# A change to a kernel

A Trainium2 kernel in raw Bass. Each change is traced through the code before it is run; then its result is given, and at the end why.

## The inputs

From the reference program:

~~~python
D_MODEL = 1024
BATCH = 1
SEQ = 512
DEPTH = 2
EPS = 1e-6
ROPE_THETA = 500000.0
Q_BLOCK = 128
D_FF = 2816
NEG_BIG = -1e30
FORCE_SCORE = 1e9
A_HEADS = 6
A_Q_RANK = 192
A_KV_RANK = 128
A_NOPE = 64
A_ROPE = 32
A_V = 64
B_HEADS = 6
B_KV_GROUPS = 2
B_HPG = B_HEADS // B_KV_GROUPS
B_DH = 64
B_ROT = B_DH // 4
CMP_LEN = 32
CMP_STRIDE = 16
SLC_LEN = 64
SLC_TOPN = 16
WINDOW = 512
C_HEADS = 4
C_DH = 32
C_ROT = C_DH // 4
MIX_WIDTH = A_HEADS * A_V + B_HEADS * B_DH + C_HEADS * 2 * C_DH
A_COLS = A_Q_RANK + A_KV_RANK + A_ROPE
B_COLS = B_HEADS * B_DH + 6 * B_KV_GROUPS * B_DH + 3 * B_HEADS
C_COLS = 3 * C_HEADS * 2 * C_DH
IN_COLS = A_COLS + B_COLS + C_COLS
DEPTH_2 = 1
D_MIX = D_MODEL
ATTN_HEAD_DIM = 64
ATTN_HEADS = (D_MIX // 2) // ATTN_HEAD_DIM
ATTN_WIDTH = ATTN_HEADS * ATTN_HEAD_DIM
DILATED_PATTERNS = ((128, 1), (512, 4), (2048, 16))
ALIBI_MAX_BIAS = 8.0
HGRN_KEY_DIM = 128
HGRN_VAL_DIM = 128
HGRN_HEADS = (D_MIX - ATTN_WIDTH) // HGRN_VAL_DIM
def setup_inputs(seed=0):
    out = dict(first_inputs(seed))
    for name, value in second_inputs(seed + 1).items():
        if name != "x":
            out[name + "_2"] = value
    return out
def setup_inputs(seed=0):
    import zlib
    import numpy as np
    out = dict(_drawn_inputs(seed))
    spreads = {}
    factors = {'ffn1_norm': 3.199,
     'mla_q_norm': 8.0,
     'mla_kv_norm': 5.676,
     'nsa_pe_k': 7.491,
     'diff_lk2': 2.71,
     'diff_sub_norm': 3.958,
     'ffn2_norm': 3.801,
     'norm1_w_2': 3.356,
     'attn_q_norm_w_2': 7.552,
     'attn_k_norm_w_2': 8.0,
     'hgrn_lb_fwd_2': 7.317,
     'hgrn_lb_bwd_2': 8.0,
     'hgrn_out_norm_w_2': 5.171,
     'norm2_w_2': 4.223}
    for name, (base, spread) in spreads.items():
        noise = np.random.default_rng([zlib.crc32(name.encode()), seed]).standard_normal(out[name].shape)
        drawn = base * np.exp(spread * noise) if base else spread * noise
        out[name] = jnp.asarray(drawn.astype(out[name].dtype))
    for name, factor in factors.items():
        out[name] = (out[name] * factor).astype(out[name].dtype)
    return out
~~~

## The kernel

This version passes the check below. Parts that the changes do not touch are left out, as marked.

~~~python
import math
import numpy as np
import concourse.bass as bass
from concourse import mybir
F32 = mybir.dt.float32
F32R = mybir.dt.float32r
BF16 = mybir.dt.bfloat16
I32 = mybir.dt.int32
ALU = mybir.AluOpType
ACT = mybir.ActivationFunctionType
AX = mybir.AxisListType
P = 128
D = 1024
T = 512
LAYERS = 2
KC = D // P
NT = T // P
D_FF = 2816
FFN_ITEMS = D_FF // P
# ... lines 20 to 42 left out
SLOTS = 4
# ... lines 44 to 46 left out
MIX_ITEMS = 12
MLA_ITEM, CMP_ITEM, OUT_ITEM = 3, 4, 9
SECOND_ITEMS = 16
FEATURE_ITEMS, TOKEN_ITEMS = 7, 6
SECOND_OUT = FEATURE_ITEMS + TOKEN_ITEMS
FFN_TRIPS = FFN_ITEMS // SLOTS - 1
# ... lines 53 to 84 left out
    for at, period, first, half in ((C_RA, P, 64, 16), (C_RB, 64, 0, 8), (C_RC, 32, 0, 4)):
# ... lines 86 to 90 left out
        last = np.arange(N_CMP) * CMP_STRIDE + CMP_LEN - 1
        c[:, C_CMP + i * N_CMP:C_CMP + (i + 1) * N_CMP] = np.where(last[None] <= (i * P + p)[:, None], 0, NEG)
    c[:, C_ROWM] = p >= CMP_LEN - 1
    for n, (period, first, rot) in enumerate(((P, 64, A_ROPE), (64, 0, B_ROT), (32, 0, C_ROT))):
# ... lines 95 to 114 left out
        self.at, self.own, self.reg, self.rate, self.mark = {}, {}, None, {}, {}
# ... lines 116 to 120 left out
    def next(self, sem, n=1, lag=0):
        self.at[sem.name] = self.at.get(sem.name, 0) + n
        return self.value(sem, self.at[sem.name] - lag)
    def skip(self, sem, n=1):
        self.at[sem.name] = self.at.get(sem.name, 0) + n
# ... lines 126 to 140 left out
def program(nc, ffn_w, mix_w, second_w, moe_w, x_in, pos_in, cols_in, rows_in, const_in, const2_in, out):
# ... lines 142 to 169 left out
    banks = nc.alloc_psum_tensor("banks", [P, 8 * T], F32).ap().rearrange("p (b n) -> p b n", b=8)
    bank = [banks[:, b] for b in range(8)]
# ... lines 172 to 177 left out
    w_in = [new(f"w_in{s}") for s in range(SLOTS)]
# ... lines 179 to 182 left out
    x_high, x_low, x_squared, x_summed = new("x_high", "x_low", "x_squared", "x_summed")
# ... lines 184 to 190 left out
    up_ready, silu_ready, gu_ready, down_ready, down_used = new("up_ready", "silu_ready", "gu_ready", "down_ready", "down_used")
# ... lines 192 to 194 left out
    piece_high, piece_split = new("piece_high", "piece_split")
    prod_ready, taken_act, taken_dve = new("prod_ready", "taken_act", "taken_dve")
# ... lines 197 to 202 left out
    scores_ready, max_ready, probs_ready = new("scores_ready", "max_ready", "probs_ready")
    den_ready, scaled_ready, pT_ready, pT_copied = new("den_ready", "scaled_ready", "pT_ready", "pT_copied")
    pv_ready, o_high, o_done, attended = new("pv_ready", "o_high", "o_done", "attended")
# ... lines 206 to 232 left out
    THIRDS_HI = rounded("thirds_hi", "prob", 0, 6 * T).rearrange("p (b n) -> p b n", b=3)
# ... lines 234 to 248 left out
    OUT_HI = [rounded(f"out_hi{n}", "mix", at, D).rearrange("p (k n) -> p k n", k=KC) for n, at in enumerate((7680, 10752, 11776))]
# ... lines 250 to 253 left out
    TURN, VALUES = 3, 4
# ... lines 255 to 265 left out
    AT = view(16384, T, a=NT)
# ... lines 267 to 276 left out
    AO = [table[:, 0:768].rearrange("p (i n) -> p i n", i=6), table[:, 768:1536].rearrange("p (i n) -> p i n", i=6)]
# ... lines 278 to 282 left out
    TOKENS_HI = [rounded("token_cols0", "mix", 16384, 4 * T), rounded("token_cols1", "prob", 0, 4 * T)]
# ... lines 284 to 309 left out
    def job(terms, p0, rows_, n, dst, scale=None, need=(), free=0, add=False, piece=None):
        return dict(terms=terms, p0=p0, rows=rows_, n=n, dst=dst, scale=scale, need=need, free=free, add=add, piece=piece)
    FRESH_HI = rounded("fresh_hi", "mix", 14336, 4096).rearrange("p (b n) -> p b n", b=2)
    def piece(item, at, width, c0, n, jobs, fresh=2, turns=2):
        cut = lambda a: a[:, item % SLOTS, 0:KC * width].rearrange("p (k n) -> p k n", k=KC)[:, :, c0:c0 + n]
        hi = FRESH_HI[:, 1 - at % 2] if at < fresh else (PIECE_HI[:, 0], PIECE_HI[:, 1], FRESH_HI[:, 1])[(at - 2) % turns]
        hi = hi[:, 0:KC * n].rearrange("p (k n) -> p k n", k=KC)
        lo = cut(ring_lo)
# ... lines 318 to 334 left out
    def pieces(plan, width, item, at, fresh=2, turns=2):
# ... lines 336 to 344 left out
    def mixer_jobs(b):
        r = []
        def feature(item, c0, m, dst, scale=None):
# ... lines 348 to 350 left out
            lo = cut(ring_lo)
# ... lines 352 to 382 left out
    def project_out(b, hi=MIXED_HI, lo=MIXED_LO):
        r, at = [], 0
        for n, width in enumerate((384, 384, 256)):
            plan = [(c, min(256, width - c), feats([(P * j, P, x[:, 3 * n + c // P + j], 0, None) for j in range(min(2, (width - c) // P))],
                                                   hi, lo, add=True)) for c in range(0, width, 256)]
# ... lines 388 to 390 left out
    def mixed_out(b):
        r = []
        for q in range(KC):
            item, c0, width = b + q // 3, P * (q % 3), 384 if q < 6 else 256
            cut = lambda a: a[:, item % SLOTS, 0:KC * width].rearrange("p (k n) -> p k n", k=KC)[:, :, c0:c0 + P]
            hi, lo = OUT_HI[q % 3], cut(ring_lo)
            r.append(job([t for k in range(KC) for t in in_parts(hi[:, k], lo[:, k], MIXED_HI[:, k, :], MIXED_LO[:, k, :])], 0, P, T, x[:, q],
                         add=True, free=int(q in (2, 5, 7)), piece=dict(item=item, first=c0 == 0, raw=cut(ring), hi=hi, lo=lo)))
        return r
    SECOND_FEATURES = [X[:, j] for X in (QD, KD, ZF, ZB, HQ) for j in range(4)]
    SECOND_TOKENS = [V[:, :, c:c + 256] for V in (GG, VI, VD) for c in (0, 256)]
    FEATURES = len(SECOND_FEATURES)
    def second_jobs(b):
        r = []
        for f, dst in enumerate(SECOND_FEATURES):
            item, c0, width = b + f // 3, P * (f % 3), 384 if f < 18 else 256
            cut = lambda a: a[:, item % SLOTS, 0:KC * width].rearrange("p (k n) -> p k n", k=KC)[:, :, c0:c0 + P]
            hi, lo = THIRDS_HI[:, f % 3][:, 0:D].rearrange("p (k n) -> p k n", k=KC), cut(ring_lo)
            r.append(job([t for k in range(KC) for t in in_parts(hi[:, k], lo[:, k], h_hi[:, k, :], h_lo[:, k, :])], 0, P, T, dst,
                         free=int(f % 3 == 2 or f == FEATURES - 1), piece=dict(item=item, first=c0 == 0, raw=cut(ring), hi=hi, lo=lo)))
        for n, dst in enumerate(SECOND_TOKENS):
            item = b + FEATURE_ITEMS + n
            cut = lambda a: a[:, item % SLOTS, 0:KC * 256].rearrange("p (k n) -> p k n", k=KC)
            hi, lo = TOKENS_HI[n % 2].rearrange("p (k n) -> p k n", k=KC), cut(ring_lo)
# ... lines 415 to 419 left out
    def two(sides, to, first=True, last=True, gate=(None, None), bias=None):
        return dict(tiles=[t for t, _ in sides], vs=[v for _, v in sides], to=to, first=first, last=last, gate=gate, bias=bias, at=0)
    def in_order(pairs):
        at = -1
# ... lines 424 to 430 left out
    def mixer_pairs():
        r = []
        for n in range(C_HEADS // 2):
            for comp in range(2):
                sides = []
                for m in (2 * n, 2 * n + 1):
                    s = slice(64 * (m % 2) + 32 * comp, 64 * (m % 2) + 32 * comp + 32)
                    sides.append(causal(QC[s, n], KCc[s, n], lambda j, m=m: VC[:, j, 64 * m:64 * m + 64]))
                r.append(two(sides, 6 + n, comp == 0, comp == 1, ([LAM[:, 3:4]] * NT,) * 2 if comp else (None, None)))
        for j in range(B_HPG):
            gates = lambda w: [[GATE[:, i, 3 * (g * B_HPG + j) + w:3 * (g * B_HPG + j) + w + 1] for i in range(NT)] for g in range(B_GROUPS)]
            half = [slice(64 * g, 64 * g + 64) for g in range(B_GROUPS)]
            r.append(two([([dict(q=QB[s, j, i * P:(i + 1) * P], k=KCMP[s, :], n=N_CMP, mask=(cmp16(i), 0), blocks=1, rows=N_CMP)
                            for i in range(NT)], [VCMP[0:N_CMP, g, :]]) for g, s in enumerate(half)], 3 + j, True, False, gates(0)))
            for w in (1, 2):
                r.append(two([causal(QB[s, j], KB[s, 1 + w], lambda t, g=g, w=w: VB[:, t, 128 * (w - 1) + 64 * g:128 * (w - 1) + 64 * g + 64])
                              for g, s in enumerate(half)], 3 + j, False, w == 2, gates(w)))
        for n in range(A_HEADS // 2):
            r.append(two([causal(QA[0:96, m], KA[0:96, m], lambda j, m=m: VA[:, j, 64 * m:64 * m + 64]) for m in (2 * n, 2 * n + 1)], n))
        return in_order(r)
# ... lines 451 to 460 left out
    def turned_keys(slot):
        return ring[:, slot % SLOTS, :].rearrange("p (b e n) -> p b e n", b=3, e=2)
    def pairs_done(pairs, a, lag):
        n = a - lag - VALUES
        done = n >= 0 and n % NT == NT - 1 and n // NT < len(pairs)
        return pairs[n // NT] if done and pairs[n // NT]["last"] else None
    def normed_pairs(pairs, a, lag):
# ... lines 468 to 473 stand in the diff
    def mla_groups(l):
        a = COL_MLAQ + 2 * l
        return [dict(src=[(CQ[:, 0], sq[:, 0]), (CQ[0:64, 1], sq[0:64, 1])], gain=[col(a), col(a + 1, slice(0, 64))], rms=QUERY_RMS, width=A_QR),
# ... lines 477 to 491 left out
    def meet(e, c, own):
        e.drain().then_inc(met[own], c.one(met[own]))
        for s in met.values():
            e.wait_ge(s, c.own[met[own].name])
    PAIRS = [[(1, 0), (2, 1), (3, 2), (2, 0), (3, 1), (3, 0)], [(0, 1), (1, 2), (2, 3), (0, 2), (1, 3), (0, 3)]]
# ... lines 497 to 534 left out
    def _(sp):
# ... lines 536 to 539 left out
        def load_loop(n, src, trips):
            with sp.Fori(1, 1 + trips) as i:
                for r in range(SLOTS):
                    done, v = released[n + r]
# ... lines 544 to 591 left out
    def _(pool):
# ... lines 593 to 595 left out
        def mixer_inputs(b):
            pieces_ = [j["piece"] for j in mixer_jobs(b) if j["piece"]]
            turns, done = turned_pairs(), c.at.get(rope_done.name, 0)
            def low(*list_):
                for n in list_:
                    q = pieces_[n]
                    pool.wait_ge(piece_high, c.next(piece_high))
                    pool.wait_ge(cos_done, c.made(cos_done))
                    pool.tensor_tensor(q["lo"], q["raw"], q["hi"].bitcast(F32), ALU.subtract).then_inc(piece_split, 1)
# ... lines 605 to 640 left out
        def gemm(jobs, parts):
            for n, q in enumerate([j["piece"] for j in jobs if j["piece"]]):
                if n == 1:
                    parts()
                pool.wait_ge(piece_high, c.next(piece_high))
                pool.tensor_tensor(q["lo"], q["raw"], q["hi"].bitcast(F32), ALU.subtract).then_inc(piece_split, 1)
        def transposed(raw, hi, lo):
# ... lines 648 to 661 stand in the diff
            w, s = ring[:, (base + n) % SLOTS, 0:2048], W_UP[:, n % 2]
            pool.wait_ge(w_high, c.next(w_high))
            pool.tensor_tensor(s[:, 1], w, s[:, 0].bitcast(F32), ALU.subtract).then_inc(up_split, 1)
        def down_low(base, n):
            w, s = ring[:, (base + n) % SLOTS, 2048:3072], W_DOWN[:, n % 2]
            pool.wait_ge(w_high, c.next(w_high))
            pool.tensor_tensor(s[:, 1], w, s[:, 0].bitcast(F32), ALU.subtract).then_inc(down_split, 1)
        def ffn_start(base):
            up_low(base, 0)
# ... lines 671 to 683 stand in the diff
        def ffn(base):
            for n in range(SLOTS):
                up_low(base, n + 2)
                down_low(base, n + 1)
            with pool.Fori(0, FFN_TRIPS) as i:
# ... lines 689 to 693 left out
            for n in range(SLOTS * (FFN_TRIPS + 1), FFN_ITEMS - 1):
                if n + 2 < FFN_ITEMS:
                    up_low(base, n + 2)
                down_low(base, n + 1)
        for l in range(LAYERS):
            b = l * per_layer
            ffn_start(b)
# ... lines 701 to 707 stand in the diff
        for n, q in enumerate([j["piece"] for j in second_jobs(base_second) if j["piece"]]):
            pool.wait_ge(piece_high, c.next(piece_high))
            pool.tensor_tensor(q["lo"], q["raw"], q["hi"].bitcast(F32), ALU.subtract).then_inc(piece_split, 1)
        pool.wait_ge(second_in, 16)
        meet(pool, c, "pool")
        attention(dilated_pairs())
        meet(pool, c, "pool")
        def total_less_cum():
            for d in range(2):
                pool.wait_ge(scan_ready, c.next(scan_ready))
                pool.wait_ge(decay_ready, c.next(decay_ready, 0))
                pool.tensor_tensor(pair(DD[d][:, 0], NT), BC[d][:, :, P:P + 1].to_broadcast([P, NT, P]),
                                   cum(d), ALU.subtract).then_inc(diff_ready, 1)
        total_less_cum()
        for m in range(H_HEADS):
# ... lines 723 to 725 left out
            for n, w in enumerate(LEVELS):
                for d in range(2):
# ... lines 728 to 732 left out
                    pool.tensor_tensor(DD[d][:, n % 2].rearrange("p (i j w) -> p i j w", i=NT, w=2 * w), v,
                                       v[:, :, :, r:r + 1].to_broadcast([P, NT, 64 // w, 2 * w]), ALU.subtract).then_inc(diff_ready, 1)
# ... lines 735 to 747 left out
    def _(act):
        c = Count()
        def arrived(n):
            act.wait_ge(w_in[n % SLOTS], c.next(w_in[n % SLOTS], 16))
        def up_high(base, n):
            arrived(base + n)
            act.activation(W_UP[:, n % 2, 0], ring[:, (base + n) % SLOTS, 0:2048], ACT.Copy).then_inc(w_high, 1)
        def down_high(base, n):
            act.wait_ge(down_ready, c.next(down_ready, KC, lag=2 * KC))
            act.activation(W_DOWN[:, n % 2, 0], ring[:, (base + n) % SLOTS, 2048:3072], ACT.Copy).then_inc(w_high, 1)
# ... lines 758 to 766 left out
        def x_part(k, gain, hi, after=None):
# ... lines 768 to 771 left out
            act.activation(hi[:, k], x[:, k], ACT.Copy, scale=col(gain + k)).then_inc(x_high, 1)
        def x_square(k):
            if k > 2:
                act.wait_ge(x_summed, c.at.get(x_summed.name, 0) + max(k - 3, 1))
            act.activation(SQUARES[k % 3], x[:, k], ACT.Square).then_inc(x_squared, 1)
            if k == KC - 1:
                c.skip(x_summed, KC - 1)
        def x_root():
            act.wait_ge(mean_ready, c.next(mean_ready))
# ... lines 781 to 791 stand in the diff
            lows = [j["piece"] for j in mixed_out(b)]
            done = c.at.get(prod_ready.name, 0)
            def high(n):
# ... lines 795 to 815 stand in the diff
            todo = [j["piece"] for j in jobs if j["piece"]]
            def high():
                if todo:
                    q = todo.pop(0)
                    if q["first"]:
                        arrived(q["item"])
                    act.wait_ge(prod_ready, c.next(prod_ready, 0))
                    act.activation(q["hi"], q["raw"], ACT.Copy).then_inc(piece_high, 1)
            return high
        def gemm(jobs, high=None, ahead=False):
            for n, j in enumerate(jobs):
# ... lines 827 to 835 left out
                act.wait_ge(prod_ready, c.next(prod_ready))
                act.activation(j["dst"], bank[n % 4][j["p0"]:j["p0"] + j["rows"], 0:j["n"]], ACT.Copy,
                               scale=j["scale"] or 1.0).then_inc(taken_act, 1)
        def transposed(dst, high=None):
# ... lines 840 to 845 left out
        def project_mixed(jobs):
            high = highs(jobs)
# ... lines 848 to 853 left out
        def ffn(base):
# ... lines 855 to 857 left out
            def next_up_high(n):
                act.wait_ge(up_ready, c.next(up_ready))
# ... lines 860 to 870 left out
            with act.Fori(0, FFN_TRIPS) as i:
                c.loop(i, {gate_scaled: SLOTS, up_ready: SLOTS, down_ready: SLOTS * KC, **{s: 16 for s in w_in}})
                for r in range(SLOTS):
                    silu(r)
                    next_up_high(r + 2)
                    down_high(base, r + 1)
                c.looped(FFN_TRIPS)
            for n in range(SLOTS * (FFN_TRIPS + 1), FFN_ITEMS):
                silu(n)
                if n + 2 < FFN_ITEMS:
                    next_up_high(n + 2)
                else:
# ... lines 883 to 894 stand in the diff
                        n, by = u["tiles"][e][i]["n"], 2 * (a % 4) + e
                        src = PROBS[:, a % 4, e, 0:n] if u["bias"] is not None else SCORES[a % 2][:, e, 0:n]
                        act.activation(PROBS[:, a % 4, e, 0:n], src, ACT.Exp, bias=NM[:, 2 * (a % 2) + e:2 * (a % 2) + e + 1],
                                       accum_out=DEN[:, by:by + 1]).then_inc(probs_ready, 1)
                t = a - TURN
                if 0 <= t < steps and pairs[t // NT]["bias"] is not None:
                    act.wait_ge(pT_ready, turns + 2 * t + 2)
                    act.wait_ge(pv_ready, max(sums + t - 2, 0))
                    act.activation(PT[:, t % 3], banks[:, 2:4], ACT.Copy).then_inc(pT_copied, 1)
                u = pairs_done(pairs, a, 1)
                if u:
                    act.wait_ge(pv_ready, sums + NT * (pairs.index(u) + 1))
                    o = bank[4 + u["at"] % 2]
                    if u["bias"] is not None:
                        act.activation(h[:, u["to"]], o, ACT.Copy).then_inc(o_done, 1)
                    elif u["to"] >= 6:
                        act.wait_ge(o_raw, c.next(o_raw))
                        act.activation(QC[:, u["to"] - 6], KCc[:, u["to"] - 6], ACT.Square).then_inc(o_squared, 1)
                    else:
                        act.activation(MIXED_HI[:, u["to"]], o, ACT.Copy).then_inc(o_high, 1)
                if normed_pairs(pairs, a, 5):
                    act.wait_ge(o_mean, c.next(o_mean))
                    act.activation(rms, rms, ACT.Sqrt).then_inc(o_root, 1)
                u = normed_pairs(pairs, a, 7)
                if u:
                    act.wait_ge(o_normed, c.next(o_normed))
                    act.activation(MIXED_HI[:, u["to"]], KCc[:, u["to"] - 6], ACT.Copy).then_inc(o_high, 1)
            c.skip(pT_ready, 2 * steps)
            c.skip(pv_ready, steps)
        def mixer_inputs(l, b):
            jobs = mixer_jobs(b)
            pieces_ = [(n, j["piece"]) for n, j in enumerate(jobs) if j["piece"]]
            done, other, turned_ = (c.at.get(v.name, 0) for v in (prod_ready, taken_dve, values_turned))
            def high(*list_):
                for n in list_:
                    q = pieces_[n][1]
                    if q["first"]:
                        arrived(q["item"])
                    if n > 2:
                        act.wait_ge(prod_ready, done + pieces_[n - 3][0] + 1)
                    act.activation(q["hi"], q["raw"], ACT.Copy).then_inc(piece_high, 1)
            def take(*list_):
                for n in list_:
                    act.wait_ge(prod_ready, done + n + 1)
# ... lines 939 to 941 left out
            def take_values(t):
                act.wait_ge(values_turned, turned_ + t + 1)
                act.activation(TURNED_VALUES[t], bank[6 + t % 2].rearrange("p (i n) -> p i n", i=NT), ACT.Copy).then_inc(values_act, 1)
            queries, keys = mla_groups(l)
            high(0, 1, 2)
            for k in range(KC):
# ... lines 948 to 960 stand in the diff
            high(7, 8)
            for n in (MLA_ITEM, CMP_ITEM, CMP_ITEM + 1):
                c.skip(w_in[(b + n) % SLOTS], 16)
            take(*LATENT_JOBS[0:7])
            high(9)
# ... lines 966 to 985 left out
        def second_inputs(b):
            jobs = second_jobs(b)
            pieces_ = [(n, j["piece"]) for n, j in enumerate(jobs) if j["piece"]]
            done, evicted = c.at.get(prod_ready.name, 0), c.at.get(taken_dve.name, 0)
            sums, sums2 = c.at.get(x_summed.name, 0), c.at.get(x2_summed.name, 0)
            def high(n):
                q = pieces_[n][1]
                if q["first"]:
                    arrived(q["item"])
                if n == FEATURES:
                    act.wait_ge(head_sums, 8)
                elif n == FEATURES + 1:
                    act.wait_ge(prod_ready, done + FEATURES)
                elif n > FEATURES + 1:
                    act.wait_ge(prod_ready, done + pieces_[n - 1][0])
                elif 2 < n < FEATURES:
                    act.wait_ge(prod_ready, done + n - 2)
                act.activation(q["hi"], q["raw"], ACT.Copy).then_inc(piece_high, 1)
# ... lines 1004 to 1010 left out
            act.wait_ge(up_ready, c.next(up_ready, 0))
            high(0)
            high(1)
            high(2)
            act.wait_ge(gains_ready, 1)
            for k in range(KC):
                act.wait_ge(down_used, c.next(down_used))
# ... lines 1018 to 1028 stand in the diff
                    act.wait_ge(head_sums, max(n - 8, 0))
                    act.activation(HEAD_SQ[(n - 3) % 6], SECOND_FEATURES[n - 3], ACT.Square).then_inc(head_squared, 1)
                if 8 <= n < 16:
                    act.wait_ge(head_mean, n - 7)
# ... lines 1033 to 1038 left out
                if n > 16:
                    act.wait_ge(taken_dve, evicted + n)
                    act.activation(SECOND_FEATURES[n - 1], SECOND_FEATURES[n - 1], ACT.Silu)
            high(FEATURES + 1)
            act.wait_ge(taken_dve, evicted + FEATURES)
            act.activation(SECOND_FEATURES[-1], SECOND_FEATURES[-1], ACT.Silu)
            act.wait_ge(column_copied, 1)
            for n in range(FEATURES, len(jobs)):
# ... lines 1047 to 1051 left out
                act.wait_ge(prod_ready, done + n + 1)
                act.activation(jobs[n]["dst"], bank[n % 6][:, 0:256], ACT.Silu if t < 2 else ACT.Copy, scale=RCOL[:, i:i + 1]).then_inc(taken_act, 1)
# ... lines 1054 to 1061 left out
        for l in range(LAYERS):
            b = l * per_layer
            ffn_start(b, COL_FFN1 + 8 * l, down_used if l else None)
            ffn(b)
            c.skip(down_used, (FFN_ITEMS - 1) * KC)
# ... lines 1067 to 1073 stand in the diff
        second_inputs(base_second)
        meet(act, c, "act")
        attention(dilated_pairs(), turned_keys(base_second + SECOND_ITEMS - 1))
        meet(act, c, "act")
# ... lines 1078 to 1123 left out
        norm(norm_x(COL_N2), after=taken_dve)
# ... lines 1125 to 1142 left out
        def expert_pair(even, slot, first=False, last=False):
# ... lines 1144 to 1159 left out
        expert_pair(1, None, last=True)
# ... lines 1161 to 1163 left out
    def _(pe):
        c = Count()
        mm = nc.tensor.matmul
# ... lines 1167 to 1169 left out
        def first_pair(outs, parts, hi, lo, ready, sums=True):
# ... lines 1171 to 1190 left out
        def arrived(n):
            pe.wait_ge(w_in[n % SLOTS], c.next(w_in[n % SLOTS], 16))
        def gemm(jobs, split=True, parts=None, into=0):
            for n, j in enumerate(jobs):
# ... lines 1195 to 1200 left out
                if split:
                    taken = (taken_act, taken_dve)[n % 2]
# ... lines 1203 to 1218 left out
        def mixer_inputs(l, b):
# ... lines 1220 to 1226 left out
            def taken(n):
# ... lines 1228 to 1326 left out
            c.skip(taken_act, len(LATENT_JOBS))
            c.skip(taken_dve, len(jobs) - len(LATENT_JOBS))
            for n in range(6, 9):
# ... lines 1330 to 1356 stand in the diff
            jobs = second_jobs(b)
            act0, dve0 = c.at.get(taken_act.name, 0), c.at.get(taken_dve.name, 0)
            def taken(n):
                if n < FEATURES:
                    pe.wait_ge(taken_dve, dve0 + n + 1)
                else:
                    pe.wait_ge(taken_act, act0 + n - FEATURES + 1)
            pe.wait_ge(piece_split, c.next(piece_split, 2))
            sides = [(lambda k, p=jobs[n]["piece"]: p["hi"][:, k], lambda k, p=jobs[n]["piece"]: p["lo"][:, k]) for n in range(2)]
            first_pair([bank[n] for n in range(2)], sides, h_hi, h_lo, (prod_ready, prod_ready), sums=False)
            for n, j in enumerate(jobs):
                if n > 1:
                    if j["piece"]:
                        pe.wait_ge(piece_split, c.next(piece_split))
# ... lines 1371 to 1375 left out
                    last.then_inc(prod_ready, 1)
                if n == 2:
                    x_sums()
                    pe.wait_ge(x2_summed, KC - 1)
                    mm(bank[6], ones, SQ_SUM2, start=True, stop=True).then_inc(sums2_ready, 1)
# ... lines 1381 to 1393 left out
        def ffn(base, hi, lo, hidden):
# ... lines 1395 to 1401 left out
            def up(n):
                pe.wait_ge(up_split, c.next(up_split))
                w = W_UP[:, n % 2].rearrange("p s (a k n) -> p s a k n", a=2, k=KC)
                for a in range(2):
# ... lines 1406 to 1409 left out
                    last.then_inc((gate_ready, up_ready)[a], 1)
            def down(n):
# ... lines 1412 to 1414 left out
                for q in range(KC):
# ... lines 1416 to 1418 left out
                    mm(bank[4 + q % 4], w[:, 1, P * q:P * q + P], g[:, 0], start=False, stop=True).then_inc(down_ready, 1)
# ... lines 1420 to 1423 left out
            with pe.Fori(0, FFN_TRIPS) as i:
# ... lines 1425 to 1427 left out
                    down(r)
                c.looped(FFN_TRIPS)
            for n in range(SLOTS * (FFN_TRIPS + 1), FFN_ITEMS):
# ... lines 1431 to 1442 stand in the diff
                    pe.wait_ge(probs_ready, max(exps + 2 * (a - 1), 0))
                sides = [t[i] for t in u["tiles"]]
                n, o = sides[0]["n"], SCORES[a % 2]
                wide = 256 if sides[0]["q"].shape[0] <= 64 else T
                for c0 in range(0, n, wide):
                    for e, t in enumerate(sides):
                        c1 = min(c0 + wide, n)
                        last = mm(o[:, e, c0:c1], t["q"], t["k"][:, c0:c1], start=c0 == 0, stop=True, skip_group_check=True)
                for e, t in enumerate(sides):
                    if t["mask"] is not None:
                        m, at = t["mask"]
                        last = mm(o[:, e, at:at + m.shape[1]], ident16, m, start=False, stop=True, skip_group_check=True)
# ... lines 1455 to 1461 stand in the diff
                        last = nc.tensor.transpose(bank[2 + e][0:t["rows"], P * j:P * j + P],
# ... lines 1463 to 1477 stand in the diff
                    scores(a)
                if 0 <= a - TURN < steps:
# ... lines 1480 to 1485 stand in the diff
                    mm(bank[4 + u["at"] % 2], cst(C_BLK, P), QC[:, u["to"] - 6], start=True, stop=True).then_inc(o_sums, 1)
            c.skip(probs_ready, 2 * steps)
            c.skip(max_ready, steps)
            c.skip(pT_copied, steps)
            c.skip(o_done, 1 + pairs[-1]["at"])
        for l in range(LAYERS):
            b = l * per_layer
            ffn(b, *FFN_X[0])
# ... lines 1494 to 1501 stand in the diff
        meet(pe, c, "pe")
        attention(dilated_pairs(), turned_keys(base_second + SECOND_ITEMS - 1))
        pe.drain().then_inc(attended, 1)
        meet(pe, c, "pe")
        for m in range(H_HEADS):
# ... lines 1507 to 1531 left out
            for I in range(NT):
                terms = [(AT[:, I], I)] + [(AO[d][:, n], J) for d in range(2) for n, (i, J) in enumerate(PAIRS[d]) if i == I]
# ... lines 1534 to 1595 left out
        def expert_pair(odd, before, first=False, last=False):
# ... lines 1597 to 1612 left out
        expert_pair(0, None, first=True)
# ... lines 1614 to 1623 left out
    def _(dve):
        c = Count()
        V = nc.vector
# ... lines 1627 to 1673 left out
        def second_inputs():
            done = c.at.get(prod_ready.name, 0)
# ... lines 1676 to 1733 left out
        def mixer_inputs(l):
            jobs, turns = mixer_jobs(0), turned_pairs()
            done, turned_ = c.at.get(prod_ready.name, 0), c.at.get(values_turned.name, 0)
# ... lines 1737 to 1826 left out
        def gate_part(n):
            dve.wait_ge(gate_ready, c.next(gate_ready))
            V.tensor_tensor(SILU[:, n % 2], bank[n % 2], rms, ALU.mult).then_inc(gate_scaled, 1)
            dve.wait_ge(silu_ready, c.next(silu_ready))
            step(V.tensor_tensor(SILU[:, n % 2], SILU[:, n % 2], rms, ALU.mult))
        def hidden_parts(n, hidden):
            g = hidden[:, n % 2]
            dve.wait_ge(up_ready, c.next(up_ready))
            V.tensor_tensor(GU[:, n % 2], SILU[:, n % 2], bank[2 + n % 2], ALU.mult)
            step(V.tensor_tensor(g[:, 0], SILU[:, n % 2], bank[2 + n % 2], ALU.mult))
            V.tensor_tensor(g[:, 1], GU[:, n % 2], g[:, 0].bitcast(F32), ALU.subtract).then_inc(gu_ready, c.one(gu_ready))
        def add_down(scale):
            for q in range(KC):
                dve.wait_ge(down_ready, c.next(down_ready))
                dve.wait_ge(down_used, c.made(down_used, lag=KC - 1))
                V.scalar_tensor_tensor(x[:, q], bank[4 + q % 4], scale, x[:, q], ALU.mult, ALU.add).then_inc(down_used, c.one(down_used))
        def ffn(gain, hi, lo, hidden, rest=True, aside=()):
            def both(n):
                gate_part(n + 1)
                add_down(0.5)
                hidden_parts(n + 1, hidden)
# ... lines 1848 to 1853 left out
            for n in range(SLOTS):
                both(n)
                if n < len(aside):
                    aside[n]()
            with dve.Fori(0, FFN_TRIPS) as i:
                c.loop(i, {gate_ready: SLOTS, silu_ready: SLOTS, up_ready: SLOTS, gu_ready: SLOTS, down_ready: SLOTS * KC,
                           down_used: SLOTS * KC, step_dve: 2 * SLOTS})
# ... lines 1861 to 1873 stand in the diff
                    x_sum(n - 1)
            x_rest(gain, hi, lo, KC - 1)
            x_sum(KC - 1)
        def attention(pairs, PT, factor=1.0, gain=None):
# ... lines 1878 to 1888 stand in the diff
                    at = 384 - P * i
                    dve.wait_ge(pT_ready, max(turns + 2 * (a - 3), 0))
                    dve.wait_ge(scores_ready, c.next(scores_ready))
# ... lines 1892 to 1896 left out
                V.tensor_reduce(NM[:, 2 * (a % 2):2 * (a % 2) + 2], src, AX.X, ALU.max, negate=True).then_inc(max_ready, 1)
            def reciprocal(a):
                dve.wait_ge(probs_ready, c.next(probs_ready, 2))
# ... lines 1900 to 1906 stand in the diff
                dve.wait_ge(pv_ready, max(sums + a - 2, 0))
                V.tensor_copy(PT[0:t["rows"], a % 3, :, 0:P * t["blocks"]], banks[0:t["rows"], 2:4, 0:P * t["blocks"]]).then_inc(pT_copied, 1)
            def result(u):
# ... lines 1910 to 1912 left out
                if u["to"] >= 6:
                    dve.wait_ge(pv_ready, sums + NT * (pairs.index(u) + 1))
                    V.tensor_copy(KCc[:, u["to"] - 6], o).then_inc(o_raw, 1)
                else:
                    dve.wait_ge(o_high, c.next(o_high))
                    V.tensor_tensor(MIXED_LO[:, u["to"]], o, MIXED_HI[:, u["to"]].bitcast(F32), ALU.subtract).then_inc(o_done, 1)
            for a in range(steps + VALUES + 9):
# ... lines 1920 to 1931 left out
                    V.tensor_scalar(rms, bank[4 + u["at"] % 2], 1.0 / (64 * factor ** 2), EPS / factor ** 2, ALU.mult, ALU.add).then_inc(o_mean, 1)
                    c.skip(o_done)
                u = normed_pairs(pairs, a, 6)
                if u:
                    dve.wait_ge(o_root, c.next(o_root))
                    step(V.reciprocal(rms, rms))
                    raw = KCc[:, u["to"] - 6]
# ... lines 1939 to 2086 left out
        def expert_pair(i, first=False):
# ... lines 2088 to 2096 left out
        expert_pair(0, first=True)
# ... lines 2098 to 2107 left out
def kernel(**inputs):
# ... lines 2109 to 2133 left out
    for l in range(LAYERS):
# ... lines 2135 to 2149 left out
        tiles = [tiled(v) for v in parts]
# ... lines 2151 to 2191 left out
~~~

## The check

Each version is built for the chip and then run in the instruction-level simulator with its race detector on. The run must end, and the outputs must be finite and agree with the reference within bounds. A version can fail by a data race, a semaphore race, a deadlock, NaN or inf, wrong values, a read of memory that it has not written, or a refusal by the build. The simulator fills memory that was never written with NaN and refuses most reads of bytes that still belong to an earlier tile.

## Change 1, to the kernel above

~~~diff
--- before.py
+++ after.py
@@ -468,6 +468,10 @@
         u = pairs_done(pairs, a, lag)
         return u if u is not None and u["to"] >= 6 else None
     HB = view(16384, 2 * 896, a=2)
+    OUT_BANKS = (0, 1, 6, 7, 4, 5)
+    HIGHS_AT, LOWS_AT = (57, 59, 61), (58, 60, 62)
+    def row_of(pairs, a):
+        return a % NT
     def norm_x(at):
         return [dict(src=[x[:, k] for k in range(KC)], dst=[h[:, k] for k in range(KC)], gain=[col(at + k) for k in range(KC)],
                      rows=[P] * KC, ones=ones, width=D)]
@@ -648,14 +652,19 @@
             for q in range(KC):
                 pool.wait_ge(fold_copied, c.next(fold_copied))
                 pool.tensor_tensor(lo(q), raw(q), hi(q).bitcast(F32), ALU.subtract).then_inc(fold_split, 1)
-        def attention(pairs):
+        def attention(pairs, lows=()):
             for a in range(NT * len(pairs)):
-                u, i = pairs[a // NT], a % NT
+                if lows and a in LOWS_AT:
+                    out_low(lows[LOWS_AT.index(a)])
+                u, i = pairs[a // NT], row_of(pairs, a)
                 pool.wait_ge(den_ready, c.next(den_ready))
                 for e in range(2):
                     v = PROBS[:, a % 4, e, 0:u["tiles"][e][i]["n"]]
                     by = 2 * (a % 4) + e
                     pool.tensor_scalar(v, v, RDEN[:, by:by + 1], u["gate"][e][i] if u["gate"][e] else 1.0, ALU.mult, ALU.mult).then_inc(scaled_ready, 1)
+        def out_low(q):
+            pool.wait_ge(piece_high, c.next(piece_high))
+            pool.tensor_tensor(q["lo"], q["raw"], q["hi"].bitcast(F32), ALU.subtract).then_inc(piece_split, 1)
         def mixed_parts():
             transposed(lambda q: h[:, q] if q < 4 else OT[:, q], lambda q: OT_HI[:, q], lambda q: OT_LO[:, q])
         def up_low(base, n):
@@ -671,13 +680,8 @@
             up_low(base, 1)
             down_low(base, 0)
         def mixed(b, base):
-            lows = [j["piece"] for j in mixed_out(b)]
-            def low(*list_):
-                for n in list_:
-                    q = lows[n]
-                    pool.wait_ge(piece_high, c.next(piece_high))
-                    pool.tensor_tensor(q["lo"], q["raw"], q["hi"].bitcast(F32), ALU.subtract).then_inc(piece_split, 1)
-            low(*range(KC))
+            for j in mixed_out(b)[len(LOWS_AT):]:
+                out_low(j["piece"])
             up_low(base, 0)
             up_low(base, 1)
             down_low(base, 0)
@@ -701,7 +705,7 @@
             ffn(b)
             mixer_inputs(b + FFN_ITEMS)
             meet(pool, c, "pool")
-            attention(mixer_pairs())
+            attention(mixer_pairs(), [j["piece"] for j in mixed_out(b + FFN_ITEMS + OUT_ITEM)])
             mixed(b + FFN_ITEMS + OUT_ITEM, b + FFN_ITEMS + MIX_ITEMS)
             ffn(b + FFN_ITEMS + MIX_ITEMS)
         pool.dma_start(table[:, 0:N_CONST2], const2_in).then_inc(second_in, 16)
@@ -781,11 +785,13 @@
             act.activation(rms, rms, ACT.Sqrt).then_inc(root_ready, 1)
         def ffn_start(base, gain, after):
             up_high(base, 0)
+            if base:
+                act.wait_ge(up_ready, c.next(up_ready, 0))
+            up_high(base, 1)
             for k in range(KC):
                 x_part(k, gain, h_hi, after)
             for k in range(KC):
                 x_square(k)
-            up_high(base, 1)
             x_root()
             down_high(base, 0)
         def mixed(b, base, gain):
@@ -795,21 +801,20 @@
                 q = lows[n]
                 if q["first"]:
                     arrived(q["item"])
-                if n > 2:
-                    act.wait_ge(prod_ready, done + n - 2)
+                act.wait_ge(prod_ready, done + n - 2)
                 act.activation(q["hi"], q["raw"], ACT.Copy).then_inc(piece_high, 1)
-            high(0)
-            high(1)
             for n in range(KC + 1):
-                if n + 2 < KC:
+                if n and n + 2 < KC:
                     high(n + 2)
                 if n == KC - 2:
                     up_high(base, 0)
                 if n:
                     x_part(n - 1, gain, FFN_X[1][0], taken_dve)
+                if n == KC:
+                    up_high(base, 1)
+                if n:
                     x_square(n - 1)
             c.skip(prod_ready, KC)
-            up_high(base, 1)
             x_root()
             down_high(base, 0)
         def highs(jobs):
@@ -883,12 +888,17 @@
                     c.skip(up_ready)
                 if n + 1 < FFN_ITEMS:
                     down_high(base, n + 1)
-        def attention(pairs, PT):
+        def attention(pairs, PT, highs=()):
             steps = NT * len(pairs)
             turns, sums = c.at.get(pT_ready.name, 0), c.at.get(pv_ready.name, 0)
             for a in range(steps + VALUES + 9):
+                if highs and a in HIGHS_AT:
+                    q = highs[HIGHS_AT.index(a)]
+                    if q["first"]:
+                        arrived(q["item"])
+                    act.activation(q["hi"], q["raw"], ACT.Copy).then_inc(piece_high, 1)
                 if a < steps:
-                    u, i = pairs[a // NT], a % NT
+                    u, i = pairs[a // NT], row_of(pairs, a)
                     act.wait_ge(max_ready, c.next(max_ready))
                     act.wait_ge(pT_ready, max(turns + 2 * (a - 3), 0))
                     for e in range(2):
@@ -948,13 +958,14 @@
                 x_part(k, COL_MIX + 8 * l, h_hi, down_used)
             for k in range(KC):
                 x_square(k)
+            high(3, 4)
             x_root()
             latents = queries["src"] + keys["src"]
             for n, (v, squares) in enumerate(latents):
                 act.wait_ge(taken_dve, other + n + 1)
                 act.activation(squares, v, ACT.Square).then_inc(mla_squared, 1)
-                high(n + 3)
-            high(6)
+                if n:
+                    high(n + 4)
             for g in (queries, keys):
                 act.wait_ge(mla_mean, c.next(mla_mean))
                 act.activation(g["rms"], g["rms"], ACT.Sqrt).then_inc(mla_root, 1)
@@ -1018,11 +1029,13 @@
                 act.activation(h_hi[:, k], x[:, k], ACT.Copy, scale=G12[:, k:k + 1]).then_inc(x_high, 1)
             for k in range(KC):
                 square(k)
+            high(3)
+            high(4)
             x_root()
             act.wait_ge(mean_ready, c.next(mean_ready))
             act.activation(FINAL_RMS, FINAL_RMS, ACT.Sqrt).then_inc(root_ready, 1)
             for n in range(FEATURES):
-                if n + 3 < FEATURES:
+                if 1 < n < FEATURES - 3:
                     high(n + 3)
                 if 3 <= n < 11:
                     act.wait_ge(taken_dve, evicted + n - 2)
@@ -1067,7 +1080,7 @@
             b += FFN_ITEMS
             mixer_inputs(l, b)
             meet(act, c, "act")
-            attention(mixer_pairs(), turned_keys(b + MIX_ITEMS))
+            attention(mixer_pairs(), turned_keys(b + MIX_ITEMS), [j["piece"] for j in mixed_out(b + OUT_ITEM)])
             mixed(b + OUT_ITEM, b + MIX_ITEMS, COL_FFN2 + 8 * l)
             ffn(b + MIX_ITEMS)
             c.skip(down_used, (FFN_ITEMS - 1) * KC)
@@ -1330,27 +1343,40 @@
                 c.skip(w_in[(b + n) % SLOTS], 16)
         def mixed(b):
             jobs, order = mixed_out(b), (6, 7, 3, 4, 5, 0, 1, 2)
-            freed, taken = c.at.get(o_done.name, 0) - KC, c.at.get(taken_dve.name, 0)
+            freed, taken = c.at.get(o_done.name, 0), c.at.get(taken_dve.name, 0)
+            exps = c.at.get(probs_ready.name, 0)
+            steps = NT * len(mixer_pairs())
             def terms(n, at):
                 for a in at:
                     if n == 0:
                         pe.wait_ge(o_done, freed + a + 1)
                     for part, (w, r) in enumerate(jobs[n]["terms"][3 * order[a]:3 * order[a] + 3]):
-                        last = mm(bank[4 + (n + 2) % 4], w, r, start=a + part == 0, stop=a + part == KC + 1)
+                        last = mm(bank[OUT_BANKS[n % 6]], w, r, start=a + part == 0, stop=a + part == KC + 1)
                 if at[-1] == KC - 1:
                     last.then_inc(prod_ready, 1)
-            pe.wait_ge(piece_split, c.next(piece_split, 2))
-            c.skip(w_in[b % SLOTS], 16)
-            terms(0, range(KC - 1))
-            terms(1, range(KC - 1))
+            def early(a):
+                if a == steps:
+                    pe.wait_ge(piece_split, c.next(piece_split, 2))
+                    c.skip(w_in[b % SLOTS], 16)
+                    pe.wait_ge(probs_ready, exps + 2 * (steps - 1))
+                    terms(0, range(0, 3))
+                if a == steps + 1:
+                    terms(0, range(3, 6))
+                if a == steps + 2:
+                    pe.wait_ge(probs_ready, exps + 2 * steps)
+                    terms(0, [6])
+                    terms(1, range(0, 2))
+                if a == steps + 3:
+                    terms(1, range(2, 7))
+            attention(mixer_pairs(), turned_keys(b - OUT_ITEM + MIX_ITEMS), early)
             terms(0, [KC - 1])
             terms(1, [KC - 1])
             for n in range(2, KC):
                 pe.wait_ge(piece_split, c.next(piece_split))
                 if jobs[n]["piece"]["first"]:
                     c.skip(w_in[jobs[n]["piece"]["item"] % SLOTS], 16)
-                if n > 3:
-                    pe.wait_ge(taken_dve, taken + n - 3)
+                if n > 5:
+                    pe.wait_ge(taken_dve, taken + n - 5)
                 terms(n, range(KC))
             c.skip(taken_dve, KC)
         def second_inputs(b):
@@ -1431,12 +1457,12 @@
                 if n + 1 < FFN_ITEMS:
                     up(n + 1)
                 down(n)
-        def attention(pairs, PT):
+        def attention(pairs, PT, early=None):
             steps = NT * len(pairs)
             exps, maxima, freed = (c.at.get(v.name, 0) for v in (probs_ready, max_ready, o_done))
             copies = c.at.get(pT_copied.name, 0)
             def scores(a):
-                u, i = pairs[a // NT], a % NT
+                u, i = pairs[a // NT], row_of(pairs, a)
                 if u["bias"] is not None:
                     pe.wait_ge(max_ready, max(maxima + a - 1, 0))
                 else:
@@ -1455,7 +1481,7 @@
                 last.then_inc(scores_ready, 1)
             def turn(a):
                 for e in range(2):
-                    t = pairs[a // NT]["tiles"][e][a % NT]
+                    t = pairs[a // NT]["tiles"][e][row_of(pairs, a)]
                     pe.wait_ge(pT_copied, copies + a)
                     pe.wait_ge(scaled_ready, c.next(scaled_ready))
                     for j in range(t["blocks"]):
@@ -1463,15 +1489,15 @@
                                                    PROBS[:, a % 4, e, P * j:P * j + t["rows"]], ident)
                     last.then_inc(pT_ready, 1)
             def values(a):
-                u, i = pairs[a // NT], a % NT
+                u, i = pairs[a // NT], row_of(pairs, a)
                 t, o = u["tiles"][0][i], bank[4 + u["at"] % 2]
                 pe.wait_ge(pT_copied, copies + a + 1)
-                if u["first"] and i == 0:
+                if u["first"] and a % NT == 0:
                     pe.wait_ge(o_done, max(freed + u["at"] - 1, 0))
                 for j in range(t["blocks"]):
                     for e in range(2):
                         last = mm(o[64 * e:64 * e + 64, P * i:P * i + P], u["vs"][e][j], PT[0:t["rows"], a % 3, e, P * j:P * j + P],
-                                  start=u["first"] and i == 0 and j == 0, stop=True, skip_group_check=True)
+                                  start=u["first"] and a % NT == 0 and j == 0, stop=True, skip_group_check=True)
                 last.then_inc(pv_ready, 1)
             for a in range(steps + VALUES + 9):
                 if a < steps:
@@ -1480,6 +1506,10 @@
                     turn(a - TURN)
                 if 0 <= a - VALUES < steps:
                     values(a - VALUES)
+                if early and a - VALUES == steps - 1:
+                    pe.drain().then_inc(attended, 1)
+                if early:
+                    early(a)
                 u = normed_pairs(pairs, a, 3)
                 if u:
                     pe.wait_ge(o_squared, c.next(o_squared))
@@ -1494,8 +1524,6 @@
             b += FFN_ITEMS
             mixer_inputs(l, b)
             meet(pe, c, "pe")
-            attention(mixer_pairs(), turned_keys(b + MIX_ITEMS))
-            pe.drain().then_inc(attended, 1)
             mixed(b + OUT_ITEM)
             ffn(b + MIX_ITEMS, *FFN_X[1])
         second_inputs(base_second)
@@ -1861,13 +1889,14 @@
                 for r in range(SLOTS):
                     both(r)
                 c.looped(FFN_TRIPS)
-            for n in range(SLOTS * (FFN_TRIPS + 1), FFN_ITEMS - 1):
-                both(n)
+            gate_part(FFN_ITEMS - 1)
+            hidden_parts(FFN_ITEMS - 1, hidden)
+            add_down(0.5)
             add_down(0.5)
         def mixed(gain, hi, lo):
             for n, j in enumerate(mixed_out(0)):
                 dve.wait_ge(prod_ready, c.next(prod_ready))
-                V.tensor_tensor(x[:, n], bank[4 + (n + 2) % 4], x[:, n], ALU.add).then_inc(taken_dve, 1)
+                V.tensor_tensor(x[:, n], bank[OUT_BANKS[n % 6]], x[:, n], ALU.add).then_inc(taken_dve, 1)
                 if n:
                     x_rest(gain, hi, lo, n - 1)
                 if n > 1:
@@ -1878,11 +1907,11 @@
             steps = NT * len(pairs)
             sums, turns = c.at.get(pv_ready.name, 0), c.at.get(pT_ready.name, 0)
             def maximum(a):
-                u, i = pairs[a // NT], a % NT
+                u, i = pairs[a // NT], row_of(pairs, a)
                 n = u["tiles"][0][i]["n"]
                 src = SCORES[a % 2][:, :, 0:n]
                 if u["bias"] is not None:
-                    if i == 0:
+                    if a % NT == 0:
                         for e in range(2):
                             step(V.scalar_tensor_tensor(HB[:, e], table[:, C2_DIST:C2_DIST + 896], -(2.0 ** -(u["bias"] + e + 1)),
                                                         table[:, C2_MULT:C2_MULT + 896], ALU.mult, ALU.add))
@@ -1900,7 +1929,7 @@
                 both = slice(2 * (a % 4), 2 * (a % 4) + 2)
                 V.reciprocal(RDEN[:, both], DEN[:, both]).then_inc(den_ready, 1)
             def copied(a):
-                t = pairs[a // NT]["tiles"][0][a % NT]
+                t = pairs[a // NT]["tiles"][0][row_of(pairs, a)]
                 if pairs[a // NT]["bias"] is not None:
                     return
                 dve.wait_ge(pT_ready, turns + 2 * a + 2)
~~~

### Trace

1. Hunks in order.
 - Helpers: `OUT_BANKS`, `HIGHS_AT`, `LOWS_AT`, and `row_of`, which returns `a % NT`.
 - Pool: `attention` takes `lows` and runs `out_low` before steps 58, 60, 62 (`ring_lo`, `piece_high`, `piece_split`); `mixed` keeps pieces 3 to 7.
 - Activation `ffn_start`: `up_high(base, 1)` moves forward, with a wait on `up_ready`.
 - Activation `mixed`: pieces 0 to 2 leave; `up_high(base, 1)` moves before the last `x_square`.
 - Activation `attention`: pieces 0 to 2 are rounded at 57, 59, 61 into `OUT_HI`.
 - Activation `mixer_inputs` and `second_inputs`: `high(3)`, `high(4)` go before `x_root`.
 - PE `mixed`: attention is called inside it, `early(a)` issues parts of jobs 0 and 1, and banks become 0,1,6,7,4,5.
 - PE `attention`: `early`, and `attended` is raised inside the loop.
 - Vector: FFN tail reordered, `mixed` reads the new banks, and `row_of` is used.

2. `row_of` changes no index: it is `a % NT` everywhere, and `a % NT == 0` replaces `i == 0`. Closed.

3. Step counts. `mixer_pairs` gives 4 + 9 + 3 = 16 pairs, so `steps` is 64 and the loops run to 76. `at` runs over `to` = 6,7,3,4,5,0,1,2, which matches `order`. Pairs 13, 14, 15 are the A pairs, from step 52 on.

4. Do `high` at 57 and `out_low` at 58 write live bytes? Before 57 the activation queue passed the wait for maximum 56, hence scores 56. PE issues values(51) at a = 55, earlier than scores(56), and the Trainium skill states that TensorE matmuls complete in program order. So all B and C values are finished by then. `OUT_HI` sits at 7680, 10752, 11776 of "mix"; the map of that region against QA, KA, VA is left out, so nothing is concluded.

5. Ring slots. For layer 0, `b + OUT_ITEM` = 31, slot 3; `turned_keys` uses 34, slot 2. Pieces 0 to 2 are all in item 31, and only piece 0 is `first`, so `arrived` runs once. Item 34 needs `attended`, now raised by a drain at a = 67, just after values(63), the last reader of `PT`. Closed.

6. Does the interleaving deadlock? Pool's out_low(1) at 60 needs the activation at 59, and out_low(2) at 62 needs 61; neither activation step needs that pool step. PE at a = 64 waits for two splits, pool steps 58 and 60, and for `exps + 126`, that is exps 0 to 62. PE has already issued turn(61) and values(60), while exp 63 needs turn(60) at most. At a = 65, `o_done` reaches 6, for pair 13, whose values ended at PE a = 59. At a = 66, `o_done` 7 belongs to pair 14, values(59), issued at a = 63; turn(63) is issued before `early(66)`. The Vector copies up to step 63 therefore have what they need. No cycle.

7. Counts. `freed` and `exps` are read before the attention call, so dropping `- KC` is right: attention's own skip of 8 comes later. The last wait is `freed + 8`, as before.

8. Banks at entry to jobs 0 to 5. Turns hold banks 2 and 3, values 4 and 5, leaving 0, 1, 6, 7 for `SCORES`; its definition is left out. Bank 0 is started after exp 62 and bank 1 after exp 63, and jobs 2 and 3 (banks 6, 7) follow the full wait too. If step 63 used bank 0 this would break, but nothing printed says so. Jobs 4 and 5 use 4 and 5 after `o_done` 8, hence after the last reads of both results. Job 6 (bank 0) waits `taken + 1` and job 7 (bank 1) waits `taken + 2`. Closed for entry.

9. Banks at exit. The old jobs 6 and 7 were in `4 + (n + 2) % 4` = 4 and 5. Now they are in 0 and 1. What follows on PE is `ffn(b + MIX_ITEMS, *FFN_X[1])`. In the FFN, `gate_part` reads `bank[n % 2]` and `hidden_parts` reads `bank[2 + n % 2]`, so item 0 writes banks 0 and 2. Which wait puts item 0's first write to bank 0 after Vector's `V.tensor_tensor(x[:, n], bank[OUT_BANKS[n % 6]], x[:, n], ALU.add)` for n = 6?

10. PE's own waits on `taken_dve` stop at `taken + n - 5` = `taken + 2` for n = 7; then `c.skip(taken_dve, KC)` passes over the rest without waiting. So `taken` 7, the release of bank 0 by job 6, is never waited for there.

11. Indirect order. `up_split` for item 0 follows pool `up_low(base, 0)`, which follows activation `up_high(base, 0)`, at n = KC - 2 = 6. By then the activation has done `x_part(4)`, which waits for five additions. Piece 7's split follows `high(7)`, issued in trip n = 5 before `x_part(4)`, after `prod_ready` 5. Neither covers addition 6.

12. The remaining route is `x_high`. `x_part(6)` waits for the addition of job 6, so a wait for all eight x parts would cover the read. The early place of `up_high(base, 0)`, ahead of x parts 5 to 7, fits an item 0 that accumulates part by part from k = 0. Its first product would then need only `x_part(0)`, hence addition 0. The body of `first_pair` and the opening of PE `ffn` are left out, so the exact waits are not visible. In the printed lines nothing orders the two accesses.

13. Bank 1 (job 7) is written by up(1). If that follows item 0's complete products it needs x part 7, hence addition 7. That one closes under the same reading. The Trainium skill says of PSUM that a TensorE write against a VectorE read in one bank and quadrant is a collision and is not arbitrated, so bank 0 matters even where timing usually favours the reader.

14. Activation `mixed`. `high(3)` to `high(7)` wait `done + n - 2`, the job that last read the same third of `OUT_HI`. `up_high(base, 1)` follows `x_part(7)`, so every job has been added. Closed.

15. `ffn_start`. For base > 0, `c.next(up_ready, 0)` is the full count: 20 calls of `next_up_high` plus 2 skips, so 22 ups done, and up(21) was the last reader of `W_UP[:, 1]`. The order of `w_high` is unchanged: up 0, up 1, down 0. Closed.

16. Mixer `high`: 3, 4, then n = 1 and 2 give 5 and 6; the three latents keep the sequence complete. `second_inputs`: n = 2 onward gives 5 and up. `high(3)` and `high(4)` wait on the first two products there, which need x parts already issued, not `x_root`. Closed.

17. FFN tail. FFN_TRIPS is 4, so the old loop ran n = 20 only. Now gate 21 and hidden 21 precede the addition of item 20. `hidden[:, 1]` was last read by down(19), whose eight results the addition in `both(19)` consumed. PE issues up(21) before down(20), and the activation's `down_high(21)` needs only item 19. No cycle, and no overwritten buffer.

18. Forecast. Most of the change closes. The access without a visible ordering is PE's first FFN write to bank 0 against Vector's read of job 6: the explicit waits end at `taken + 2`, and the known indirect ones at addition 5. A data race is the likeliest first failure. It rests on a part-by-part `first_pair`, so passing stays possible; the `OUT_HI` placement is the lesser doubt.

Verdict before the run: it fails with a data race (chance of passing: 42 in 100).

### Result

The version failed with a data race.

~~~text
PsumBankConflict: PSUM bank conflict (core 0): PE WRITE(banks) and the earlier DVE READ(banks) both use PSUM bank 0, partitions 0-31, and nothing orders them: the earlier instruction is DVE instruction #656 and engine PE is only synchronized with DVE instructions through #650.
Prior Instruction I-17474 : DVE TensorTensor wait:S[prod_ready]>=38 out=[dt.float32@x_set+3072:[[4096, 128], [1, 512]]] in=[dt.float32@banks_set:[[4096, 128], [1, 512]], dt.float32@x_set+3072:[[4096, 128], [1, 512]]] op=AluOpType.add  update:S[taken_dve]++1
Current Instruction I-7456 :  PE Matmult wait:S[x_high]>=17 out=[dt.float32@banks_set:[[4096, 128], [1, 512]]] in=[dt.float32r@x_parts_high_55_set:[[4096, 128], [1, 512]], dt.float32r@ffn_parts_54_set:[[14336, 128], [1, 128]]] start_tensor_calc=True stop_tensor_calc=False tile_size=(128, 128) tile_position=(0, 0) 
~~~

## Trying a fix

Steps 9 to 12 found it: DVE #656 is the addition of job 6 (`x_set+3072` is `x[:, 6]`), reading bank 0. PE's FFN matmul, waiting `x_high` >= 17, overwrites that bank while synchronized only through #650. Job 6 needs a bank that item 0 does not write first.

~~~diff
--- before.py
+++ after.py
@@ -469,5 +469,5 @@
         return u if u is not None and u["to"] >= 6 else None
     HB = view(16384, 2 * 896, a=2)
-    OUT_BANKS = (0, 1, 6, 7, 4, 5)
+    OUT_BANKS = (0, 1, 6, 7, 4, 5, 1, 6)
     HIGHS_AT, LOWS_AT = (57, 59, 61), (58, 60, 62)
     def row_of(pairs, a):
@@ -1352,5 +1352,5 @@
                         pe.wait_ge(o_done, freed + a + 1)
                     for part, (w, r) in enumerate(jobs[n]["terms"][3 * order[a]:3 * order[a] + 3]):
-                        last = mm(bank[OUT_BANKS[n % 6]], w, r, start=a + part == 0, stop=a + part == KC + 1)
+                        last = mm(bank[OUT_BANKS[n]], w, r, start=a + part == 0, stop=a + part == KC + 1)
                 if at[-1] == KC - 1:
                     last.then_inc(prod_ready, 1)
@@ -1377,5 +1377,5 @@
                     c.skip(w_in[jobs[n]["piece"]["item"] % SLOTS], 16)
                 if n > 5:
-                    pe.wait_ge(taken_dve, taken + n - 5)
+                    pe.wait_ge(taken_dve, taken + n - 4)
                 terms(n, range(KC))
             c.skip(taken_dve, KC)
@@ -1897,5 +1897,5 @@
             for n, j in enumerate(mixed_out(0)):
                 dve.wait_ge(prod_ready, c.next(prod_ready))
-                V.tensor_tensor(x[:, n], bank[OUT_BANKS[n % 6]], x[:, n], ALU.add).then_inc(taken_dve, 1)
+                V.tensor_tensor(x[:, n], bank[OUT_BANKS[n]], x[:, n], ALU.add).then_inc(taken_dve, 1)
                 if n:
                     x_rest(gain, hi, lo, n - 1)
~~~

Jobs 6 and 7 move to banks 1 and 6, whose earlier jobs 1 and 2 are released by `taken + 2` and `taken + 3`. FFN item 1 writes bank 1 after its split, hence after `up_high(base, 1)`, `x_part(7)` and all eight additions. Bank 6 is likely reused only by the complete sum or the down products. Early jobs keep their banks. The left-out `first_pair` and later, hidden faults remain the risk; passing is likely. Chance of passing: 84 in 100.

The patched version passed the check.

The pass confirms that moving job 6 off bank 0 removes the conflict; the patched version was not run on a chip. The patch cures the fault. Job 6 now waits for `taken + 2` and job 7 for `taken + 3`, one addition more each than in the failing version, because banks 1 and 6 are released by the additions of jobs 1 and 2. No run tested job 7's move alone, and the forecast's account of bank 6 rested on left-out lines.

## Why change 1 failed

The deciding rule comes from the Trainium skill's PSUM page: a TensorE write and a VectorE read of one bank and quadrant must be ordered. The page says that the chip does not arbitrate: an overlap raises a collision error and can give wrong data. The failing version was not run on a chip. Before the change `4 + (n + 2) % 4` put job 6 in bank 4 and job 7 in bank 5, away from the banks that FFN item 0 writes first.

The trace in hindsight. The forecast was right, and steps 9 to 12 decided it. Recounted, one number slips: steps 11 and 18 give different ends for the indirect waits. Step 11's five additions end at addition 4, counted from 0 as the other steps count, while step 18 says addition 5. The conclusion does not change.

Step 12 guessed the part-by-part `first_pair`, whose body is left out; `wait:S[x_high]>=17` supports it. Step 13's reading for bank 1 is supported as far as addition 6, which reads that bank in the patched version. Step 4's doubt over `OUT_HI` in "mix" and step 8's over `SCORES` rested on left-out definitions; the patched version keeps the rounding at 57, 59 and 61 and banks 0, 1, 6, 7 for jobs 0 to 3, and the check accepts both.

To carry over. When outputs move to other PSUM banks, check the last access to each bank by another engine against the first write of the phase that follows, counting that write's own wait and every wait before it in its queue, direct or indirect, and not only the reuse inside the changed loop.
